# Reworked kernel tail and deeper token gathers: sample rows summed first on the Vector engine, prompt sums split over all eight PSUM banks, completion waits moved between queues

A Trainium2 kernel in raw Bass, reviewed for correctness before it was run.

## The reference

~~~python
import math
import jax, jax.numpy as jnp
from jax import lax
import numpy as np
D_MODEL = 1024
BATCH = 1
SEQ = 512
DEPTH = 1
DEC_BATCH = 1
DEC_SEQ = 32
PAST_LEN = 128
CHUNK = 64
SSM_WIDTH = D_MODEL // 2
SSM_GROUP = 16
SSM_GROUPS = SSM_WIDTH // SSM_GROUP
SSM_STATE = 64
DT_MIN = 1e-3
DT_MAX = 1e-1
POOL_WIDTH = D_MODEL // 2
POOL_WINDOWS = (2, 4, 8, 16)
POOL_GROUPS = len(POOL_WINDOWS)
POOL_GROUP_IN = POOL_WIDTH // POOL_GROUPS
POOL_GROUP_OUT = D_MODEL // POOL_GROUPS
POOL_HIST = max(POOL_WINDOWS) - 1
N_BRANCHES = 2
IN_WIDTH = SSM_WIDTH + POOL_WIDTH + N_BRANCHES * D_MODEL
N_EXPERT_GROUPS = 4
EXPERTS_PER_GROUP = 8
N_EXPERTS = N_EXPERT_GROUPS * EXPERTS_PER_GROUP
TOP_K_INNER = 2
D_EXPERT = D_MODEL // 2
EPS = 1e-6
kernel_name = 'hybrid_s5_pool_hmoe_stream_step'
def _rmsnorm(x, g):
    xf = x.astype(jnp.float32)
    r = lax.rsqrt(jnp.mean(xf * xf, axis=-1, keepdims=True) + EPS)
    return (xf * r * g.astype(jnp.float32)).astype(x.dtype)
def _ssm_discretise(a_re, a_im, log_dt, b_re, b_im):
    lam_re = jnp.minimum(a_re.astype(jnp.float32), -1e-4)
    lam_im = a_im.astype(jnp.float32)
    dt = jnp.exp(log_dt.astype(jnp.float32))[:, None]
    mag = jnp.exp(lam_re * dt)
    ang = lam_im * dt
    abar_re = mag * jnp.cos(ang)
    abar_im = mag * jnp.sin(ang)
    num_re = abar_re - 1.0
    num_im = abar_im
    den = lam_re * lam_re + lam_im * lam_im
    k_re = (num_re * lam_re + num_im * lam_im) / den
    k_im = (num_im * lam_re - num_re * lam_im) / den
    br = b_re.astype(jnp.float32)
    bi = b_im.astype(jnp.float32)
    bbar_re = k_re[..., None] * br - k_im[..., None] * bi
    bbar_im = k_re[..., None] * bi + k_im[..., None] * br
    return abar_re, abar_im, bbar_re, bbar_im
def _scan_combine(e1, e2):
    a1r, a1i, b1r, b1i = e1
    a2r, a2i, b2r, b2i = e2
    ar = a2r * a1r - a2i * a1i
    ai = a2r * a1i + a2i * a1r
    br = a2r * b1r - a2i * b1i + b2r
    bi = a2r * b1i + a2i * b1r + b2i
    return ar, ai, br, bi
def _ssm_branch(u, h0_re, h0_im, abar_re, abar_im, bbar_re, bbar_im, c_re, c_im, d, w_glu_a, w_glu_b):
    b, l, _ = u.shape
    uf = u.astype(jnp.float32).reshape(b, l, SSM_GROUPS, SSM_GROUP)
    bu_re = jnp.einsum('blgp,gnp->blgn', uf, bbar_re)
    bu_im = jnp.einsum('blgp,gnp->blgn', uf, bbar_im)
    h0r = h0_re.astype(jnp.float32)
    h0i = h0_im.astype(jnp.float32)
    bu_re = bu_re.at[:, 0].add(abar_re * h0r - abar_im * h0i)
    bu_im = bu_im.at[:, 0].add(abar_re * h0i + abar_im * h0r)
    a_re = jnp.broadcast_to(abar_re, bu_re.shape)
    a_im = jnp.broadcast_to(abar_im, bu_im.shape)
    _, _, h_re, h_im = lax.associative_scan(_scan_combine, (a_re, a_im, bu_re, bu_im), axis=1)
    y = (jnp.einsum('blgn,gpn->blgp', h_re, c_re.astype(jnp.float32))
         - jnp.einsum('blgn,gpn->blgp', h_im, c_im.astype(jnp.float32))
         + d.astype(jnp.float32) * uf)
    g = jax.nn.gelu(y.reshape(b, l, SSM_WIDTH)).astype(u.dtype)
    out = (g @ w_glu_a) * jax.nn.sigmoid(g @ w_glu_b)
    return out, h_re[:, -1], h_im[:, -1]
def _pool_branch(u, hist, start, pool_w, pool_scale):
    b, l, _ = u.shape
    uf = u.astype(jnp.float32)
    xp = jnp.concatenate([hist.astype(jnp.float32), uf], axis=1)
    cs = jnp.cumsum(xp, axis=1)
    cs0 = jnp.concatenate([jnp.zeros((b, 1, POOL_WIDTH), jnp.float32), cs], axis=1)
    pos = start + jnp.arange(l)
    pooled = []
    for gi, w in enumerate(POOL_WINDOWS):
        c0, c1 = gi * POOL_GROUP_IN, (gi + 1) * POOL_GROUP_IN
        hi = cs0[:, POOL_HIST + 1:, c0:c1]
        lo = cs0[:, POOL_HIST + 1 - w:POOL_HIST + 1 - w + l, c0:c1]
        cnt = jnp.minimum(w, pos + 1).astype(jnp.float32)[None, :, None]
        pooled.append((hi - lo) / cnt)
    pooled = jnp.stack(pooled, axis=2)
    z = (pooled - uf.reshape(b, l, POOL_GROUPS, POOL_GROUP_IN)).astype(u.dtype)
    o = jnp.einsum('blgc,gcd->blgd', z, pool_w).reshape(b, l, D_MODEL) * pool_scale
    return o, xp[:, -POOL_HIST:].astype(u.dtype)
def _hmoe(x, g, w_router_group, w_router_expert, w_gate, w_up, w_down):
    b, l, dm = x.shape
    xn = _rmsnorm(x, g).reshape(b * l, dm)
    n = b * l
    lg = (xn @ w_router_group).astype(jnp.float32)
    pg = jax.nn.softmax(lg, axis=-1)
    grp = jnp.argmax(lg, axis=-1)
    wg = jnp.max(pg, axis=-1)
    le = jnp.einsum('nd,dge->nge', xn, w_router_expert).astype(jnp.float32)
    le_sel = le[jnp.arange(n), grp]
    top_v, top_i = lax.top_k(le_sel, TOP_K_INNER)
    wk = jax.nn.softmax(top_v, axis=-1) * wg[:, None]
    eidx = grp[:, None] * EXPERTS_PER_GROUP + top_i
    combine = jnp.sum(jax.nn.one_hot(eidx, N_EXPERTS, dtype=jnp.float32) * wk[..., None], axis=1)
    y = jnp.zeros((n, dm), jnp.float32)
    for e in range(N_EXPERTS):
        h = jax.nn.silu(xn @ w_gate[e]) * (xn @ w_up[e])
        y = y + combine[:, e:e + 1] * (h @ w_down[e]).astype(jnp.float32)
    return x + y.reshape(b, l, dm).astype(x.dtype)
def setup_inputs(seed: int = 0) -> dict:
    key = jax.random.key(seed)
    ks = jax.random.split(key, 26)
    f32 = jnp.float32
    nrm = lambda k, s, sc: jax.random.normal(k, s, f32) * sc
    n_idx = jnp.arange(SSM_STATE, dtype=f32)
    return {
        'x_prompt': nrm(ks[0], (BATCH, SEQ, D_MODEL), 1.0),
        'x_sample': nrm(ks[1], (DEC_BATCH, DEC_SEQ, D_MODEL), 1.0),
        'state_ssm_re': nrm(ks[2], (DEPTH, DEC_BATCH, SSM_GROUPS, SSM_STATE), 0.1),
        'state_ssm_im': nrm(ks[3], (DEPTH, DEC_BATCH, SSM_GROUPS, SSM_STATE), 0.1),
        'cache_pool': nrm(ks[4], (DEPTH, DEC_BATCH, POOL_HIST, POOL_WIDTH), 1.0),
        'g_mix': 1.0 + nrm(ks[5], (DEPTH, D_MODEL), 0.02),
        'w_in': nrm(ks[6], (DEPTH, D_MODEL, IN_WIDTH), D_MODEL ** -0.5),
        'ssm_a_re': -0.5 + nrm(ks[7], (DEPTH, SSM_GROUPS, SSM_STATE), 0.01),
        'ssm_a_im': math.pi * n_idx + nrm(ks[8], (DEPTH, SSM_GROUPS, SSM_STATE), 0.01),
        'ssm_log_dt': jax.random.uniform(ks[9], (DEPTH, SSM_GROUPS), f32, math.log(DT_MIN), math.log(DT_MAX)),
        'ssm_b_re': nrm(ks[10], (DEPTH, SSM_GROUPS, SSM_STATE, SSM_GROUP), (2 * SSM_GROUP) ** -0.5),
        'ssm_b_im': nrm(ks[11], (DEPTH, SSM_GROUPS, SSM_STATE, SSM_GROUP), (2 * SSM_GROUP) ** -0.5),
        'ssm_c_re': nrm(ks[12], (DEPTH, SSM_GROUPS, SSM_GROUP, SSM_STATE), SSM_STATE ** -0.5),
        'ssm_c_im': nrm(ks[13], (DEPTH, SSM_GROUPS, SSM_GROUP, SSM_STATE), SSM_STATE ** -0.5),
        'ssm_d': nrm(ks[14], (DEPTH, SSM_GROUPS, SSM_GROUP), 1.0),
        'w_glu_a': nrm(ks[15], (DEPTH, SSM_WIDTH, D_MODEL), SSM_WIDTH ** -0.5),
        'w_glu_b': nrm(ks[16], (DEPTH, SSM_WIDTH, D_MODEL), SSM_WIDTH ** -0.5),
        'pool_w': nrm(ks[17], (DEPTH, POOL_GROUPS, POOL_GROUP_IN, POOL_GROUP_OUT), POOL_GROUP_IN ** -0.5),
        'pool_scale': 1.0 + nrm(ks[18], (DEPTH, D_MODEL), 0.02),
        'w_out': nrm(ks[19], (DEPTH, D_MODEL, D_MODEL), D_MODEL ** -0.5),
        'g_ffn': 1.0 + nrm(ks[20], (DEPTH, D_MODEL), 0.02),
        'w_router_group': nrm(ks[21], (DEPTH, D_MODEL, N_EXPERT_GROUPS), D_MODEL ** -0.5),
        'w_router_expert': nrm(ks[22], (DEPTH, D_MODEL, N_EXPERT_GROUPS, EXPERTS_PER_GROUP), D_MODEL ** -0.5),
        'w_exp_gate': nrm(ks[23], (DEPTH, N_EXPERTS, D_MODEL, D_EXPERT), D_MODEL ** -0.5),
        'w_exp_up': nrm(ks[24], (DEPTH, N_EXPERTS, D_MODEL, D_EXPERT), D_MODEL ** -0.5),
        'w_exp_down': nrm(ks[25], (DEPTH, N_EXPERTS, D_EXPERT, D_MODEL), D_EXPERT ** -0.5),
        'g_final': 1.0 + nrm(jax.random.fold_in(key, 99), (D_MODEL,), 0.02),
    }
def reference(x_prompt, x_sample, state_ssm_re, state_ssm_im, cache_pool, g_mix, w_in, ssm_a_re, ssm_a_im,
              ssm_log_dt, ssm_b_re, ssm_b_im, ssm_c_re, ssm_c_im, ssm_d, w_glu_a, w_glu_b, pool_w, pool_scale,
              w_out, g_ffn, w_router_group, w_router_expert, w_exp_gate, w_exp_up, w_exp_down, g_final):
    assert x_sample.shape[1] <= CHUNK
    disc = [_ssm_discretise(ssm_a_re[li], ssm_a_im[li], ssm_log_dt[li], ssm_b_re[li], ssm_b_im[li])
            for li in range(DEPTH)]
    def trunk(x, h_re, h_im, hist, start):
        new_re, new_im, new_hist = [], [], []
        for li in range(DEPTH):
            abar_re, abar_im, bbar_re, bbar_im = disc[li]
            xn = _rmsnorm(x, g_mix[li])
            proj = xn @ w_in[li]
            u_s = proj[..., :SSM_WIDTH]
            u_p = proj[..., SSM_WIDTH:SSM_WIDTH + POOL_WIDTH]
            gate_s = proj[..., SSM_WIDTH + POOL_WIDTH:SSM_WIDTH + POOL_WIDTH + D_MODEL]
            gate_p = proj[..., SSM_WIDTH + POOL_WIDTH + D_MODEL:]
            o_s, hr, hi = _ssm_branch(u_s, h_re[li], h_im[li], abar_re, abar_im, bbar_re, bbar_im,
                                      ssm_c_re[li], ssm_c_im[li], ssm_d[li], w_glu_a[li], w_glu_b[li])
            o_p, nh = _pool_branch(u_p, hist[li], start, pool_w[li], pool_scale[li])
            merged = jax.nn.sigmoid(gate_s) * o_s + jax.nn.sigmoid(gate_p) * o_p
            x = x + merged @ w_out[li]
            x = _hmoe(x, g_ffn[li], w_router_group[li], w_router_expert[li],
                      w_exp_gate[li], w_exp_up[li], w_exp_down[li])
            new_re.append(hr)
            new_im.append(hi)
            new_hist.append(nh)
        return _rmsnorm(x, g_final), jnp.stack(new_re), jnp.stack(new_im), jnp.stack(new_hist)
    bp = x_prompt.shape[0]
    zero_state = jnp.zeros((DEPTH, bp, SSM_GROUPS, SSM_STATE), jnp.float32)
    zero_hist = jnp.zeros((DEPTH, bp, POOL_HIST, POOL_WIDTH), x_prompt.dtype)
    y_prompt, re_p, im_p, hist_p = trunk(x_prompt, zero_state, zero_state, zero_hist, 0)
    y_sample, re_s, im_s, hist_s = trunk(x_sample, state_ssm_re, state_ssm_im, cache_pool, PAST_LEN)
    sd = state_ssm_re.dtype
    cd = cache_pool.dtype
    return (y_prompt, y_sample, re_p.astype(sd), im_p.astype(sd), hist_p.astype(cd),
            re_s.astype(sd), im_s.astype(sd), hist_s.astype(cd))
_drawn_inputs = setup_inputs
def setup_inputs(seed=0):
    import zlib
    import numpy as np
    out = dict(_drawn_inputs(seed))
    spreads = {}
    factors = {'ssm_a_re': 4.435,
     'ssm_c_re': 2.732,
     'pool_scale': 3.183,
     'g_ffn': 3.255,
     'g_final': 2.848}
    for name, (base, spread) in spreads.items():
        noise = np.random.default_rng([zlib.crc32(name.encode()), seed]).standard_normal(out[name].shape)
        drawn = base * np.exp(spread * noise) if base else spread * noise
        out[name] = __import__('jax').numpy.asarray(drawn.astype(out[name].dtype))
    for name, factor in factors.items():
        out[name] = (out[name] * factor).astype(out[name].dtype)
    return out
~~~

## The kernel before

This version passed the check below.

Parts that the change does not touch are left out, as marked.

~~~python
from contextlib import ExitStack
import concourse.bass as bass
from concourse import mybir
ALU = mybir.AluOpType
ACT = mybir.ActivationFunctionType
F32 = mybir.dt.float32
I32 = mybir.dt.int32
X = mybir.AxisListType.X
P = 128
D = 1024
SEQ, DEC = 512, 32
NT = SEQ + DEC
TT = 5
ROWS = [128, 128, 128, 128, 32]
OUT_ORDER = (4, 0, 1, 2, 3)
KD = D // P
L = 8
NC = NT // L
PC = SEQ // L
G, N, Q = 32, 64, 16
NJ = G // 2
HIST = 15
WINDOWS = (2, 4, 8, 16)
NE, EG, EI = 32, 4, 8
F = 512
TILE = 64
EXTRA = (NT + TILE - 1) // TILE - 1
EPS = 1e-6
BIG = 3.0e38
NOV = NE * EXTRA * TILE
SKIP = 16384
HALF = NT // 2
SLOT = 4096
UPW = HIST + SEQ + HIST + DEC
SC = NC - PC
HW = NC + 1
O_W = 0
O_CPOW = 3 * SLOT
O_D = O_CPOW + 2 * NJ * 9 * Q
O_F = O_D + 8 * NT
O_XNT = O_F + SLOT
O_SGS = O_XNT + KD * NT
O_XTOK = O_SGS + 8 * NT
O_GB = O_XTOK + TT * D
O_MISC = O_GB + D
O_USQ = O_MISC + 1728
O_V = O_USQ + G * NC
O_UT = O_V + 4 * NT
O_Z = O_UT + 4 * UPW
O_GC = O_Z + 4 * NT
O_WR = O_GC + 2 * L * P
O_FIN = O_WR + 8 * 36
END = O_FIN + P
O_SGP = O_UC = O_XROW = O_D
O_JUNK0 = O_D + 2 * D
O_PROD = O_D + 2 * D
O_TOEP = O_ST = O_TEMP = O_F
O_MT = O_XNT
O_PARROWS = O_SGS
O_SNAT = O_RATE = O_XTOK
O_HSH = O_RATE + NJ * PC
O_RTMP = O_HSH + 2 * NJ * HW
O_COS, O_SIN = O_XTOK + 4 * D, O_XTOK + 5 * D
O_UPT = O_UT
O_POOLW = O_USQ
O_GT = O_V
O_WIN = O_D + 5 * NT
O_HISTROWS = O_USQ + D
O_X2T = O_GC
O_XG, O_XGT, O_GU = O_XTOK, O_XTOK + 2 * D, O_XTOK + 4 * D
O_SILU, O_H, O_YSB = O_GC, O_GC + 512, O_GC + D
RING = (0, SLOT, O_D, O_F, O_SGS, O_USQ, O_UT, 2 * SLOT, O_CPOW, O_XNT)
EARLY = 7
NS = len(RING)
NP = NE // 2
M_ID, M_PAR, M_HIST, M_PW, M_A4, M_TMP, M_SS, M_FIN, M_TRI, M_INV, M_MASK, M_EB = (
    0, 128, 228, 288, 576, 640, 1120, 1152, 1280, 1408, 1472, 1504)
M_ONES = 1600
TASKS = [(f"xt{i}", "act") for i in range(TT)] + [("par", "dve"), ("u0", "act"), ("ct", "dve")]
# ... lines 80 to 87 left out
NUM = {name: i for i, (name, _) in enumerate(TASKS)}
def emptied_by(owner, i):
    return sum(1 for _, o in TASKS[:i + 1] if o == owner)
def encoder_step(nc, a, out):
    ctx = ExitStack()
    with ctx:
        arena = ctx.enter_context(nc.sbuf_tensor("arena", [P, END], F32))
        ps = ctx.enter_context(nc.psum_tensor("ps", [P, 8, 512], F32))
        x2_rows = nc.dram_tensor("x2_rows", (NT, D), F32).ap()
        y_parts = nc.dram_tensor("y_parts", (4 * NT, F), F32).ap()
        ov_rows = nc.dram_tensor("ov_rows", (NOV, 4), F32).ap()
        kd = nc.dram_tensor("k_taps", (P, 512), F32).ap()
        def sem(name):
            return ctx.enter_context(nc.semaphore(name))
# ... lines 102 to 244 left out
        id_done, val_done, count_done = sem("slot_id_done"), sem("slot_val_done"), sem("count_done")
        rows_ready, slot_w_ready, counts_ready = sem("rows_ready"), sem("slot_w_ready"), sem("counts_ready")
        g_x_in, ov_ready = sem("g_x_in"), sem("overflow_entries_ready")
        outs_done = sem("outs_done")
        xg_in = [sem("xg_in0"), sem("xg_in1")]
        w_arr = [sem(f"expert_w_in{n}") for n in range(NS)]
        xt_done, xt_ready = sem("xg_turned"), sem("xg_t_ready")
        gu_done, gu_copied, gu_turned = sem("gate_up_done"), sem("gate_up_copied"), sem("gate_up_turned")
        silu_ready, h_ready, down_done, y_ready = sem("silu_ready"), sem("h_ready"), sem("down_done"), sem("y_ready")
        y_stored = [sem("y_stored0"), sem("y_stored1")]
        ov_x, ov_w, ov_y = sem("overflow_x_in"), sem("overflow_w_in"), sem("overflow_y_stored")
        ov_put, ov_in, ov_idx = sem("overflow_put"), sem("overflow_table_in"), sem("overflow_rows_ready")
        ov_skip, ov_y_idx = sem("overflow_skip"), sem("overflow_y_row")
        ov_done, ov_seen, y_all = sem("overflow_done"), sem("overflow_seen"), sem("y_all")
        x2_back, y_back = sem("x2_back"), [sem(f"y_back{i}") for i in range(TT)]
        sum_done, squares3, mean3, root3, final_ready = sem("sum_done"), sem("squares3"), sem("mean3"), sem("root3"), sem("final_ready")
        def psum_waits(eng, name):
            eng.wait_ge(psum_ready, NUM[name] + 1)
        experts = [a[f"w_exp_{n}"][0].rearrange("e (p k) n -> e p (k n)", p=P) for n in ("gate", "up", "down")]
        def w_slot(s, k):
            return slot(s).rearrange("p (k n) -> p k n", k=k)
        def expert_w(e, kind):
            l = 3 * e + kind
            return ring[l % NS].rearrange("p (k n) -> p k n", k=4 if kind == 2 else KD), w_arr[l % NS], 16 * (l // NS + 1)
        def overflow(eng, body, first=None):
            any_extra = eng.value_load(table[0:1, NE * EXTRA:NE * EXTRA + 1], min_val=0, max_val=1)
            count = eng.alloc_register()
            eng.reg_mov(count, 1)
            with eng.If(any_extra > 0):
                if first is not None:
                    first()
                with eng.Fori(0, NE * EXTRA) as i:
                    used = eng.value_load(table[0:1, bass.ds(i, 1)], min_val=0, max_val=1)
# ... lines 278 to 282 left out
        def _(sp):
            def x_rows_in(i):
                return a["x_prompt"][0, i * P:(i + 1) * P] if i < 4 else a["x_sample"][0]
            for i in range(TT):
                sp.dma_start(x_tok[:ROWS[i], i, :], x_rows_in(i)).then_inc(x_in[i], 16)
# ... lines 288 to 295 left out
            stream_in(0)
            for r, name in enumerate(("ssm_c_re", "ssm_c_im")):
                src = a[name][0].rearrange("(h j g) q n -> g h j q n", h=2, g=2)
                dst = c_in.rearrange("p (r h g n) -> p r h g n", r=2, h=2, g=2)
# ... lines 300 to 302 left out
            stream_in(1)
            for r, name in enumerate(("ssm_b_re", "ssm_b_im")):
                sp.dma_start(b_in[:, r], a[name][0].rearrange("(j g) n q -> (g n) j q", g=2)).then_inc(b_loaded, 16)
            stream_in(2)
# ... lines 307 to 312 left out
            sp.wait_ge(emptied["dve"], emptied_by("dve", NUM["fin"]))
            for n, name in enumerate(("re_p", "im_p", "re_s", "im_s")):
                sp.dma_start(out[name].rearrange("a b (j g) n -> (a b j) (g n)", g=2),
                             fin_rows[16 * n:16 * n + 16, :]).then_inc(outs_done, 16)
# ... lines 317 to 322 left out
            sp.wait_ge(emptied["act"], emptied_by("act", NUM["hist"]))
            for n, name in enumerate(("hist_p", "hist_s")):
                sp.dma_start(out[name][0, 0], hist_rows[:, n * 512:n * 512 + 512]).then_inc(hist_out, 16)
            psum_waits(sp, stream[4][2])
            stream_in(7)
            psum_waits(sp, "gp7")
            stream_in(8)
            def load(l):
                sp.dma_start(ring[l % NS], experts[l % 3][l // 3]).then_inc(w_arr[l % NS], 16)
            sp.wait_ge(merged, 8)
            psum_waits(sp, "po7")
            sp.wait_ge(emptied["dve"], emptied_by("dve", NUM["po7"]))
            sp.wait_ge(hist_out, 32)
            for l in range(EARLY):
                load(l)
            sp.wait_ge(out_done, 2 * TT)
            for l in range(EARLY, NS):
                load(l)
            for l in range(NS, 3 * NE):
                e, kind = divmod(l - NS, 3)
                if kind == 2:
                    sp.wait_ge(down_done, e + 1)
                else:
                    sp.wait_ge(gu_done, e + 1)
                load(l)
            sp.wait_ge(x2_stored, 16 * TT)
            sp.wait_ge(down_done, NE - 3)
            sp.dma_start(ring[6].rearrange("p (i d) -> p i d", i=4),
                         x2_rows[0:SEQ].rearrange("(i p) d -> p i d", p=P)).then_inc(x2_back, 16)
            sp.wait_ge(gu_done, NE - 2)
            sp.dma_start(x2_end[4][0:DEC], x2_rows[SEQ:NT]).then_inc(x2_back, 16)
            sp.wait_ge(counts_ready, 1)
            def more(i, n):
                sp.wait_ge(ov_done, n)
                for kind in range(3):
                    src = experts[kind][bass.ds(i // EXTRA, 1)].rearrange("o p n -> (o p) n")
                    sp.dma_start(ring[kind], src).then_inc(ov_w, 16)
            overflow(sp, more)
            sp.wait_ge(y_all, 1)
            for i in range(TT):
                src = y_parts[4 * i * P:4 * (i * P + ROWS[i])].rearrange("(t k) n -> t (k n)", k=4)
                sp.dma_start(y_end[i][:ROWS[i]], src).then_inc(y_back[i], 16)
            for i in range(TT):
                sp.wait_ge(final_ready, i + 1)
                dst = out["y_prompt"][0, i * P:(i + 1) * P] if i < 4 else out["y_sample"][0]
                sp.dma_start(dst, x2_end[i][:ROWS[i]]).then_inc(outs_done, 16)
            sp.wait_ge(hist_out, 32)
            sp.wait_ge(outs_done, 16 * (4 + TT))
        @block.gpsimd
        def _(pool):
            done = [0]
            def step(ins):
                done[0] += 1
                ins.then_inc(step_pool, 1)
                pool.wait_ge(step_pool, done[0])
            step(pool.memset(ident, 0.0))
            pool.affine_select(out=ident, in_=ident, compare_op=ALU.not_equal, fill=1.0, base=0,
                               pattern=[[-1, P]], channel_multiplier=1).then_inc(consts, 1)
            step(pool.memset(diag16, 0.0))
# ... lines 382 to 386 left out
            step(pool.affine_select(out=tri, in_=tri, compare_op=ALU.is_gt, fill=0.0, base=0,
                                    pattern=[[1, P]], channel_multiplier=-1))
            for gi, w in enumerate(WINDOWS):
                for c in range(HIST):
                    last = pool.memset(inv[:, gi, c:c + 1], 1.0 / min(w, c + 1))
# ... lines 392 to 411 left out
            pool.wait_ge(h_ready_y, 2)
            for gi, w in enumerate(WINDOWS):
                pool.wait_ge(emptied["act"], emptied_by("act", NUM[f"up{gi}"]))
                pool.wait_ge(halo_ready, 2)
# ... lines 416 to 436 left out
            pool.iota(slot_no, pattern=[[0, 2], [1, TILE]], base=0, channel_multiplier=0,
                      allow_small_or_imprecise_dtypes=True)
            pool.iota(prefer, pattern=[[-1, NE]], base=NE, channel_multiplier=0, allow_small_or_imprecise_dtypes=True)
            pool.iota(ebase, pattern=[[EXTRA * TILE, NE]], base=0, channel_multiplier=0,
                      allow_small_or_imprecise_dtypes=True)
            pool.iota(row_no, pattern=[[4 * P, TT], [2, 2]], base=1, channel_multiplier=4,
                      allow_small_or_imprecise_dtypes=True)
            pool.iota(skip_row, pattern=[[0, 1]], base=SKIP, channel_multiplier=4, allow_small_or_imprecise_dtypes=True)
            step(pool.memset(half_less_1, -1.0))
            pool.memset(half_less_1[64:P], 0.0).then_inc(route_consts, 1)
            for n, i in enumerate(OUT_ORDER):
                pool.wait_ge(x2_ready, 2 * n + 2)
                pool.dma_start(x2_rows[i * P:i * P + ROWS[i]], x_tok[:ROWS[i], i, :]).then_inc(x2_stored, 16)
            def gather(j):
                pool.indirect_dma_start(
                    out=xg[j % 2], out_offset=None, in_=x2_rows,
                    in_offset=bass.IndirectOffsetOnAxis(ap=x_row[:, j:j + 1], axis=0),
                    bounds_check=NT - 1, oob_is_err=False).then_inc(xg_in[j % 2], 16)
            pool.wait_ge(x2_stored, 16 * TT)
            pool.wait_ge(rows_ready, 1)
            for j in range(2):
                gather(j)
            for e in range(NE):
                if e % 2 == 0 and 2 <= e // 2 + 1 < NP:
                    pool.wait_ge(xt_done, e // 2)
                    gather(e // 2 + 1)
                pool.wait_ge(y_ready, e + 1)
                pool.indirect_dma_start(
                    out=y_parts, out_offset=bass.IndirectOffsetOnAxis(ap=y_row[:, e:e + 1], axis=0),
                    in_=y_sb[e % 2], in_offset=None, bounds_check=4 * NT - 1, oob_is_err=False).then_inc(y_stored[e % 2], 16)
            for par in range(2):
                pool.wait_ge(y_stored[par], 16 * NP)
            pool.wait_ge(counts_ready, 1)
            pool.sem_inc(ov_done, 1)
            def put_entries():
                pool.wait_ge(ov_ready, 1)
                for i in range(TT):
                    for k in range(2):
                        pool.indirect_dma_start(
                            out=ov_rows, out_offset=bass.IndirectOffsetOnAxis(ap=ov_row[:ROWS[i], i, k:k + 1], axis=0),
                            in_=ov_entry[:ROWS[i], i, k, :], in_offset=None,
                            bounds_check=NOV - 1, oob_is_err=False).then_inc(ov_put, 16)
                pool.wait_ge(ov_put, 16 * 2 * TT)
            def more(i, n):
                for half in range(2):
                    pool.dma_start(ov_tab[half * TILE:(half + 1) * TILE], ov_rows[bass.ds(i * TILE, TILE), :]).then_inc(ov_in, 16)
                pool.wait_ge(ov_idx, n)
                pool.sem_inc(ov_seen, 1)
                pool.indirect_dma_start(
                    out=xg[0][0:TILE], out_offset=None, in_=x2_rows,
                    in_offset=bass.IndirectOffsetOnAxis(ap=ov_x_row[0:TILE], axis=0),
                    bounds_check=NT - 1, oob_is_err=False).then_inc(ov_x, 16)
                pool.wait_ge(y_ready, n + NE)
                pool.sem_inc(ov_seen, 1)
                pool.indirect_dma_start(
                    out=y_parts, out_offset=bass.IndirectOffsetOnAxis(ap=ov_y_row, axis=0),
                    in_=y_sb[0], in_offset=None, bounds_check=4 * NT - 1, oob_is_err=False).then_inc(ov_y, 16)
                pool.wait_ge(ov_y, n * 16)
                pool.sem_inc(ov_done, 1)
            overflow(pool, more, put_entries)
            pool.sem_inc(y_all, 1)
        @block.scalar
        def _(act):
            def load(dst, src, s):
                act.dma_start(dst, src).then_inc(s, 16)
            def emptying(ins):
                ins.then_inc(emptied["act"], 1)
            load(g_b, a["g_mix"][0:1].to_broadcast((P, D)), g_in)
            par_dst = [(0, "ssm_a_re"), (16, "ssm_a_im"), (32, "state_ssm_re"), (48, "state_ssm_im")]
            for r, name in par_dst:
                src = a[name][0] if name[:3] == "ssm" else a[name][0, 0]
                load(par_rows[r:r + 16, :], src.rearrange("(j g) n -> j (g n)", g=2), small_in)
            load(dt_rows, a["ssm_log_dt"][0].rearrange("(j g) -> j g", g=2), small_in)
            load(par_rows[80:84, :], a["ssm_d"][0].rearrange("(b g) q -> b (g q)", b=4), small_in)
            load(par_rows[84:92, :], a["pool_scale"][0].rearrange("(m p) -> m p", p=P), small_in)
            load(par_rows[92:100, :], a["g_ffn"][0].rearrange("(k p) -> k p", p=P), small_in)
            load(cache_rows, a["cache_pool"][0, 0], small_in)
            act.wait_ge(ss_ready, 1)
            act.activation(misc(M_SS + 24, 1), rstd[:, 0:1], ACT.Sqrt)
            def square(i):
                act.wait_ge(x_in[i], 16)
                if i:
                    act.wait_ge(squares, i)
                act.activation(junk0[:ROWS[i]], x_tok[:ROWS[i], i, :], ACT.Square,
                               accum_out=ss[:ROWS[i], i:i + 1]).then_inc(squares, 1)
            square(0)
            for i in range(TT):
                if i + 1 < TT:
                    square(i + 1)
                act.wait_ge(mean_sq, i + 1)
                act.activation(rstd[:ROWS[i], i:i + 1], ss[:ROWS[i], i:i + 1], ACT.Sqrt).then_inc(root, 1)
            for i in range(TT):
                psum_waits(act, f"xt{i}")
# ... lines 530 to 532 left out
            def halves(ap):
                return ap.rearrange("p (h t) -> p h t", h=2)
            def evacuate(name, dst, func):
                psum_waits(act, name)
# ... lines 537 to 583 left out
            def square(n, half):
# ... lines 585 to 588 left out
                act.activation(junk1[:ROWS[i], half * F:(half + 1) * F], x_tok[:ROWS[i], i, half * F:(half + 1) * F],
                               ACT.Square, accum_out=(ss, ss2)[half][:ROWS[i], i:i + 1]).then_inc(squares2, 1)
            def turned_out(n, half):
                r = ROWS[OUT_ORDER[n]]
# ... lines 593 to 597 left out
            def root_out(n):
                i = OUT_ORDER[n]
                act.wait_ge(mean2, n + 1)
                act.activation(rstd[:ROWS[i], i:i + 1], ss[:ROWS[i], i:i + 1], ACT.Sqrt).then_inc(root2, 1)
            def exps_out(n):
                i = OUT_ORDER[n]
                r = ROWS[i]
                act.wait_ge(neg_ready, n + 1)
                if n:
                    act.wait_ge(val_ready, n)
                act.activation(exps[:r], lgt[:r, 0:EG], ACT.Exp, bias=neg_g[:r], accum_out=e_sum[:r]).then_inc(exp_ready, 1)
                act.activation(e_2[:r], m_2[:r], ACT.Exp, bias=neg_1[:r]).then_inc(exp_ready, 1)
                act.activation(misc(M_SS + 24, 1), misc(M_ID, 1), ACT.Sqrt if n + 1 < TT else ACT.Silu)
            for n in range(TT):
                square(n, 0)
# ... lines 613 to 622 left out
            act.wait_ge(squares2, 2 * TT)
            load(g_b, a["g_final"].rearrange("(o d) -> o d", o=1).to_broadcast((P, D)), g_in)
            def gate_up_out(par, done, scale):
                act.wait_ge(gu_done, done)
                act.activation(gu_rows[par], ps[:, 2 + par, :], ACT.Copy, scale=scale).then_inc(gu_copied, 1)
            def gate(par, turned):
                act.wait_ge(gu_turned, turned)
                src = ps[:, 4 + par, :].rearrange("p (k t) -> p k t", k=4)
                act.activation(silu[par], src[:, :, 0:TILE], ACT.Silu).then_inc(silu_ready, 1)
            act.wait_ge(slot_w_ready, 1)
            for e in range(NE):
                if e >= 2:
                    act.wait_ge(gu_turned, e - 1)
                gate_up_out(e % 2, e + 1, slot_w[:, 1, e:e + 1])
                if e >= 2:
                    act.wait_ge(h_ready, e - 1)
                gate(e % 2, e + 1)
            act.wait_ge(counts_ready, 1)
            def more(i, n):
                act.wait_ge(ov_idx, n)
                gate_up_out(0, n + NE, ov_tab[:, 2:3])
                gate(0, n + NE)
            overflow(act, more)
            act.activation(misc(M_SS + 24, 1), misc(M_ID, 1), ACT.Sqrt)
            for i in range(TT):
                act.wait_ge(sum_done, i + 1)
                if i:
                    act.wait_ge(squares3, i)
                act.activation(junk2[:ROWS[i]].rearrange("p (h n) -> p h n", h=2), ps[:ROWS[i], 2 * (i % 4):2 * (i % 4) + 2, :],
                               ACT.Square, accum_out=ss[:ROWS[i], i:i + 1]).then_inc(squares3, 1)
                act.wait_ge(mean3, i + 1)
                act.activation(rstd[:ROWS[i], i:i + 1], ss[:ROWS[i], i:i + 1], ACT.Sqrt).then_inc(root3, 1)
        @block.vector
        def _(dve):
            done = [0]
            def step(ins):
                done[0] += 1
                ins.then_inc(step_dve, 1)
                dve.wait_ge(step_dve, done[0])
            def tt(out_, x0, x1, op):
                step(dve.tensor_tensor(out_, x0, x1, op))
            def ts(out_, x0, s0, op0, s1=None, op1=None):
                if op1 is None:
                    step(dve.tensor_scalar(out_, x0, s0, None, op0))
                else:
                    step(dve.tensor_scalar(out_, x0, s0, s1, op0, op1))
            def stt(out_, x0, s0, x1, op0, op1):
# ... lines 670 to 677 left out
            taken = [0]
            def empty(ins, read=False):
                taken[0] += 1
                ins.then_inc(emptied["dve"], 1)
                if read:
                    dve.wait_ge(emptied["dve"], taken[0])
            step(dve.memset(ss, 1.0))
            dve.memset(rstd, 1.0).then_inc(ss_ready, 1)
            dve.wait_ge(small_in, 16 * 9)
            for g in range(2):
# ... lines 688 to 690 left out
            for i in range(TT):
                r = ROWS[i]
                mean, root_i = ss[:r, i:i + 1], rstd[:r, i:i + 1]
                dve.wait_ge(squares, i + 1)
                dve.tensor_scalar(mean, mean, 1.0 / D, EPS, ALU.mult, ALU.add).then_inc(mean_sq, 1)
# ... lines 696 to 700 left out
                dve.scalar_tensor_tensor(out=xn_row[i % 2][:r], in0=x_tok[:r, i, :], scalar=root_i,
                                         in1=g_b[:r], op0=ALU.mult, op1=ALU.mult).then_inc(xn_ready, 1)
            psum_waits(dve, "par")
            pp = pair(NUM["par"])
            step(dve.tensor_copy(prm, pp[:, 0, 0:100]))
# ... lines 706 to 893 left out
            def scan_half(f):
# ... lines 895 to 899 left out
                for part in range(2):
                    dve.tensor_tensor_scan(flat[part], flat[2], flat[part], 0.0, ALU.mult, ALU.add).then_inc(scanned, 1)
                dve.wait_ge(scanned, 8 * f + 2)
                dve.tensor_tensor(held, v_re, s_j, ALU.mult).then_inc(scanned, 1)
# ... lines 904 to 966 left out
            def residual(n, half):
# ... lines 968 to 970 left out
                if r == P:
                    x_i = x_tok[:, i, half * F:(half + 1) * F]
                    dve.tensor_tensor(x_i, ps[:, 2 * (n % 2) + half, :], x_i, ALU.add).then_inc(x2_ready, 1)
                else:
                    for g in (2 * half, 2 * half + 1):
# ... lines 976 to 1076 left out
            dve.sem_inc(slot_w_ready, 1)
            def x_out(par, turned, t=P):
                dve.wait_ge(xt_done, turned)
                src = ps[:, 0:2, :].rearrange("p h (k t) -> p (h k) t", k=4)
                dve.tensor_tensor(xg_t[par][:, :, 0:t], src[:, :, 0:t], g_x.unsqueeze(2).to_broadcast((P, KD, t)),
# ... lines 1082 to 1090 left out
            ts(best[0:1], best[0:1], float(TILE), ALU.is_gt)
            dve.tensor_copy(table[:, NE * EXTRA:NE * EXTRA + 1], best[0:1]).then_inc(counts_ready, 1)
            dve.wait_ge(counts_ready, 1)
            tt(ov_mul, onehot, ebase.unsqueeze(1).unsqueeze(1).to_broadcast((P, TT, 2, NE)), ALU.mult)
            step(dve.tensor_reduce(ov_f, ov_mul, X, ALU.add))
# ... lines 1096 to 1101 left out
            step(dve.tensor_copy(ov_entry[:, :, :, 1], weight))
            dve.tensor_copy(ov_entry[:, :, :, 2], rstd.unsqueeze(2).to_broadcast((P, TT, 2))).then_inc(ov_ready, 1)
            def hidden(par, ready):
                dve.wait_ge(silu_ready, ready)
                src = ps[:, 4 + par, :].rearrange("p (k t) -> p k t", k=4)
                dve.tensor_tensor(h[par], src[:, :, TILE:2 * TILE], silu[par], ALU.mult).then_inc(h_ready, 1)
            def result(par, done, scale):
                dve.wait_ge(down_done, done)
                dve.tensor_scalar(y_sb[par], ps[:, 6 + par, :], scale, None, ALU.mult).then_inc(y_ready, 1)
            for e in range(NE):
                if e >= 2:
                    dve.wait_ge(down_done, e - 1)
                hidden(e % 2, e + 1)
                if e % 2 == 0 and e + 2 < NE:
                    j = e // 2 + 1
                    if j >= 2:
                        dve.wait_ge(gu_done, 2 * j - 2)
                    x_out(j % 2, j + 1)
                if e >= 2:
                    dve.wait_ge(y_stored[e % 2], 16 * (e // 2))
                result(e % 2, e + 1, slot_w[:, 0, e:e + 1])
            def more(i, n):
                dve.wait_ge(ov_in, n * 32)
                dve.tensor_scalar(ov_unused, ov_tab[:, 0:1], 0.0, skip_row, ALU.is_equal, ALU.mult).then_inc(ov_skip, 1)
                dve.wait_ge(ov_skip, n)
                dve.scalar_tensor_tensor(out=ov_y_row, in0=ov_tab[:, 0:1], scalar=half_less_1, in1=ov_unused,
                                         op0=ALU.add, op1=ALU.add).then_inc(ov_y_idx, 1)
                dve.wait_ge(ov_y_idx, n)
                dve.tensor_scalar(ov_x_row, ov_y_row, 2, None, ALU.logical_shift_right).then_inc(ov_idx, 1)
                x_out(0, n + NP, TILE)
                hidden(0, n + NE)
                result(0, n + NE, ov_tab[:, 1:2])
            overflow(dve, more)
            dve.wait_ge(g_in, 32)
            for i in range(TT):
                r = ROWS[i]
                dve.wait_ge(squares3, i + 1)
                mean, root_i = ss[:r, i:i + 1], rstd[:r, i:i + 1]
                dve.tensor_scalar(mean, mean, 1.0 / D, EPS, ALU.mult, ALU.add).then_inc(mean3, 1)
                dve.wait_ge(mean3, i + 1)
                dve.wait_ge(root3, i + 1)
                inverse_root(mean, root_i)
                halves_of = [x.rearrange("p (h n) -> p h n", h=2) for x in (x2_end[i][:r], g_b[:r])]
                dve.scalar_tensor_tensor(out=halves_of[0], in0=ps[:r, 2 * (i % 4):2 * (i % 4) + 2, :], scalar=root_i,
                                         in1=halves_of[1], op0=ALU.mult, op1=ALU.mult).then_inc(final_ready, 1)
        @block.tensor
        def _(pe):
            def begin(name):
                i = NUM[name]
                if i >= 4:
                    owner = TASKS[i - 4][1]
                    pe.wait_ge(emptied[owner], emptied_by(owner, i - 4))
                return pair(i)
            def end(ins):
                ins.then_inc(psum_ready, 1)
            pe.wait_ge(consts, 1)
            for i in range(TT):
                dst, r = begin(f"xt{i}"), ROWS[i]
                pe.wait_ge(xn_ready, i + 1)
                for k in range(KD):
                    last = pe.transpose(dst[:, k // 4, (k % 4) * P:(k % 4) * P + r],
                                        xn_row[i % 2][:r, k * P:(k + 1) * P], ident[0:r, 0:r])
                end(last)
            pe.wait_ge(small_in, 16 * 9)
            pe.wait_ge(dt_ready, 2)
            dst = begin("par")
            pe.transpose(dst[:, 0, 0:100], par_rows, ident[0:100, 0:100])
            for g in range(4):
                last = pe.transpose(dst[:, 0, 128 + 15 * g:143 + 15 * g], cache_rows[:, g * P:(g + 1) * P],
                                    ident[0:HIST, 0:HIST])
            end(last)
            pe.wait_ge(emptied["act"], emptied_by("act", NUM["xt4"]))
            def project(name, w, rhs, m, kk):
                dst = begin(name)
                for hh in range(2):
                    for k in range(kk):
                        last = pe.matmul(dst[:, hh, 0:HALF], w[:, k, m * P:(m + 1) * P],
                                         rhs[:, k, hh * HALF:(hh + 1) * HALF], start=(k == 0), stop=(k == kk - 1))
                end(last)
            def arrived(b):
                pe.wait_ge(w_stream[b % 3], 16 * (b // 3 + 1))
                return w_slot(b % 3, 4 if b in (6, 7) else 8)
            w = arrived(0)
            project("u0", w, xn_t, 0, KD)
            pe.wait_ge(c_loaded, 16 * 8)
            dst = begin("ct")
            for n in range(4):
                last = pe.transpose(dst[:, 0, n * P:(n + 1) * P], c_in[:, n * P:(n + 1) * P], ident)
            end(last)
            for m in range(1, 4):
# ... lines 1192 to 1308 left out
            pe.wait_ge(merged, 8)
            def out_part(n, part):
                i, half = OUT_ORDER[n], part // 4
                for k in (2 * (part % 4), 2 * (part % 4) + 1):
# ... lines 1313 to 1394 left out
            slot_values(TT - 1)
            def turn_x(par, rows):
                blocks = xg[par].rearrange("t (q k) -> t k q", k=KD)
                for k in range(KD):
# ... lines 1399 to 1401 left out
                    else:
                        last = pe.matmul(*turned, start=True, stop=True)
                last.then_inc(xt_done, 1)
            def gate_up(par, x_t, w_gate, w_up):
                for k in range(KD):
                    for n, w in enumerate((w_gate, w_up)):
                        last = pe.matmul(ps[n * TILE:(n + 1) * TILE, 2 + par, :], x_t[:, k, :], w[:, k, :],
                                         start=(k == 0), stop=(k == KD - 1))
                last.then_inc(gu_done, 1)
            def turn_gate_up(par):
                blocks = gu_rows[par].rearrange("t (q k) -> t k q", k=4)
                for k in range(4):
                    last = pe.transpose(ps[:, 4 + par, k * P:(k + 1) * P], blocks[:, k, :], ident)
                last.then_inc(gu_turned, 1)
            def down(par, w_down):
                for k in range(4):
                    for half in range(2):
# ... lines 1419 to 1421 left out
            def weights(e, kind):
                view, arrived_at, count = expert_w(e, kind)
                pe.wait_ge(arrived_at, count)
                return view
            pe.wait_ge(xg_in[0], 16)
            turn_x(0, P)
            pe.wait_ge(rows_ready, 1)
            pe.wait_ge(before_ready, TT)
            pe.matmul(ps[:, 7, 256:256 + NE], ones, before, start=True, stop=True).then_inc(count_done, 1)
            for e in range(NE + 1):
                if e < NE:
# ... lines 1433 to 1435 left out
                    gate_up(e % 2, xg_t[e // 2 % 2][:, :, e % 2 * TILE:(e % 2 + 1) * TILE], weights(e, 0), weights(e, 1))
                    if e % 2 and e + 1 < NE:
                        j = e // 2 + 1
                        pe.wait_ge(xg_in[j % 2], 16 * (j // 2 + 1))
                        turn_x(j % 2, P)
                if e:
# ... lines 1442 to 1446 left out
                    if e == 2:
                        pe.wait_ge(counts_ready, 1)
                    down((e - 1) % 2, weights(e - 1, 2))
                if e < NE:
# ... lines 1451 to 1454 left out
            pe.wait_ge(y_ready, NE)
            pe.wait_ge(counts_ready, 1)
            def more(i, n):
                pe.wait_ge(ov_x, n * 16)
                turn_x(0, TILE)
                pe.wait_ge(xt_ready, n + NP)
                pe.wait_ge(ov_w, n * 48)
                gate_up(0, xg_t[0][:, :, 0:TILE], ring[0].rearrange("p (k n) -> p k n", k=KD),
                        ring[1].rearrange("p (k n) -> p k n", k=KD))
                pe.wait_ge(gu_copied, n + NE)
                turn_gate_up(0)
                pe.wait_ge(h_ready, n + NE)
                down(0, ring[2].rearrange("p (k n) -> p k n", k=4))
            overflow(pe, more)
            pe.wait_ge(x2_back, 32)
            for i in range(TT):
                r = ROWS[i]
                pe.wait_ge(y_back[i], 16)
                if i >= 4:
                    pe.wait_ge(final_ready, i - 3)
                for half in range(2):
                    parts = (x2_end[i][:r, half * F:(half + 1) * F], y_end[i][:r, half * F:(half + 1) * F],
                             y_end[i][:r, D + half * F:D + (half + 1) * F])
                    for n, part in enumerate(parts):
                        last = pe.matmul(ps[:r, 2 * (i % 4) + half, :], ident[0:r, 0:r], part, start=(n == 0), stop=(n == 2))
                last.then_inc(sum_done, 1)
_INS = ["x_prompt", "x_sample", "state_ssm_re", "state_ssm_im", "cache_pool", "g_mix", "w_in", "ssm_a_re",
        "ssm_a_im", "ssm_log_dt", "ssm_b_re", "ssm_b_im", "ssm_c_re", "ssm_c_im", "ssm_d", "w_glu_a", "w_glu_b",
        "pool_w", "pool_scale", "w_out", "g_ffn", "w_router_group", "w_router_expert", "w_exp_gate", "w_exp_up",
        "w_exp_down", "g_final"]
_OUTS = [("y_prompt", (1, SEQ, D)), ("y_sample", (1, DEC, D)), ("re_p", (1, 1, G, N)), ("im_p", (1, 1, G, N)),
         ("hist_p", (1, 1, HIST, 512)), ("re_s", (1, 1, G, N)), ("im_s", (1, 1, G, N)), ("hist_s", (1, 1, HIST, 512))]
def kernel(**inputs):
    import numpy as _np
    import concourse.bacc as _bacc
    from concourse import mybir as _mybir
    from concourse.bass_utils import run_bass_kernel_spmd as _run
    nc = _bacc.Bacc("TRN2", target_bir_lowering=False, num_devices=1)
    arrays, args, outs = {}, {}, {}
    for name in _INS:
        arr = _np.ascontiguousarray(inputs[name])
        arrays[f"in_{name}"] = arr
        args[name] = nc.dram_tensor(f"in_{name}", arr.shape, _mybir.dt.from_np(arr.dtype), kind="ExternalInput").ap()
    for name, shape in _OUTS:
        outs[name] = nc.dram_tensor(f"out_{name}", shape, F32, kind="ExternalOutput").ap()
    encoder_step(nc, args, outs)
    r = _run(nc, [arrays], core_ids=[0])
    return tuple(r.results[0][f"out_{name}"] for name, _ in _OUTS)
~~~

## The change

The change shortens the end of the kernel. The 32 sample rows are finished first, added on the Vector engine in SBUF, while TensorE puts the residual rows of the four prompt tiles into their own PSUM bank pairs before the expert results come back. The wait for the scattered expert results moves from the Pool queue to the SP queue and into the overflow branch. Token gathers are issued earlier, and the last three early weight loads are held until the first two gathers have landed.

~~~diff
--- before.py
+++ after.py
@@ -12,8 +12,9 @@
 NT = SEQ + DEC
 TT = 5
 ROWS = [128, 128, 128, 128, 32]
 OUT_ORDER = (4, 0, 1, 2, 3)
+END_ORDER = (4, 0, 1, 2, 3)
 KD = D // P
 L = 8
 NC = NT // L
 PC = SEQ // L
@@ -256,9 +257,9 @@
         ov_put, ov_in, ov_idx = sem("overflow_put"), sem("overflow_table_in"), sem("overflow_rows_ready")
         ov_skip, ov_y_idx = sem("overflow_skip"), sem("overflow_y_row")
         ov_done, ov_seen, y_all = sem("overflow_done"), sem("overflow_seen"), sem("y_all")
         x2_back, y_back = sem("x2_back"), [sem(f"y_back{i}") for i in range(TT)]
-        sum_done, squares3, mean3, root3, final_ready = sem("sum_done"), sem("squares3"), sem("mean3"), sem("root3"), sem("final_ready")
+        sample_sum, sum_done, squares3, mean3, root3, final_ready = sem("sample_sum"), sem("sum_done"), sem("squares3"), sem("mean3"), sem("root3"), sem("final_ready")
         def psum_waits(eng, name):
             eng.wait_ge(psum_ready, NUM[name] + 1)
         experts = [a[f"w_exp_{n}"][0].rearrange("e (p k) n -> e p (k n)", p=P) for n in ("gate", "up", "down")]
         def w_slot(s, k):
@@ -335,8 +336,10 @@
             sp.wait_ge(hist_out, 32)
             for l in range(EARLY):
                 load(l)
             sp.wait_ge(out_done, 2 * TT)
+            for par in range(2):
+                sp.wait_ge(xg_in[par], 16)
             for l in range(EARLY, NS):
                 load(l)
             for l in range(NS, 3 * NE):
                 e, kind = divmod(l - NS, 3)
@@ -358,13 +361,15 @@
                     src = experts[kind][bass.ds(i // EXTRA, 1)].rearrange("o p n -> (o p) n")
                     sp.dma_start(ring[kind], src).then_inc(ov_w, 16)
             overflow(sp, more)
             sp.wait_ge(y_all, 1)
-            for i in range(TT):
+            for par in range(2):
+                sp.wait_ge(y_stored[par], 16 * NP)
+            for i in END_ORDER:
                 src = y_parts[4 * i * P:4 * (i * P + ROWS[i])].rearrange("(t k) n -> t (k n)", k=4)
                 sp.dma_start(y_end[i][:ROWS[i]], src).then_inc(y_back[i], 16)
-            for i in range(TT):
-                sp.wait_ge(final_ready, i + 1)
+            for n, i in enumerate(END_ORDER):
+                sp.wait_ge(final_ready, n + 1)
                 dst = out["y_prompt"][0, i * P:(i + 1) * P] if i < 4 else out["y_sample"][0]
                 sp.dma_start(dst, x2_end[i][:ROWS[i]]).then_inc(outs_done, 16)
             sp.wait_ge(hist_out, 32)
             sp.wait_ge(outs_done, 16 * (4 + TT))
@@ -453,23 +458,25 @@
                     in_offset=bass.IndirectOffsetOnAxis(ap=x_row[:, j:j + 1], axis=0),
                     bounds_check=NT - 1, oob_is_err=False).then_inc(xg_in[j % 2], 16)
             pool.wait_ge(x2_stored, 16 * TT)
             pool.wait_ge(rows_ready, 1)
-            for j in range(2):
+            for j in range(3):
+                if j == 2:
+                    pool.wait_ge(xt_done, 1)
                 gather(j)
             for e in range(NE):
-                if e % 2 == 0 and 2 <= e // 2 + 1 < NP:
-                    pool.wait_ge(xt_done, e // 2)
-                    gather(e // 2 + 1)
+                j = e // 2 + 3
+                if e % 2 == 0 and j < NP:
+                    pool.wait_ge(xt_done, j - 1)
+                    gather(j)
                 pool.wait_ge(y_ready, e + 1)
                 pool.indirect_dma_start(
                     out=y_parts, out_offset=bass.IndirectOffsetOnAxis(ap=y_row[:, e:e + 1], axis=0),
                     in_=y_sb[e % 2], in_offset=None, bounds_check=4 * NT - 1, oob_is_err=False).then_inc(y_stored[e % 2], 16)
-            for par in range(2):
-                pool.wait_ge(y_stored[par], 16 * NP)
-            pool.wait_ge(counts_ready, 1)
-            pool.sem_inc(ov_done, 1)
             def put_entries():
+                for par in range(2):
+                    pool.wait_ge(y_stored[par], 16 * NP)
+                pool.sem_inc(ov_done, 1)
                 pool.wait_ge(ov_ready, 1)
                 for i in range(TT):
                     for k in range(2):
                         pool.indirect_dma_start(
@@ -492,8 +499,9 @@
                     out=y_parts, out_offset=bass.IndirectOffsetOnAxis(ap=ov_y_row, axis=0),
                     in_=y_sb[0], in_offset=None, bounds_check=4 * NT - 1, oob_is_err=False).then_inc(ov_y, 16)
                 pool.wait_ge(ov_y, n * 16)
                 pool.sem_inc(ov_done, 1)
+            pool.wait_ge(counts_ready, 1)
             overflow(pool, more, put_entries)
             pool.sem_inc(y_all, 1)
         @block.scalar
         def _(act):
@@ -643,16 +651,21 @@
                 gate_up_out(0, n + NE, ov_tab[:, 2:3])
                 gate(0, n + NE)
             overflow(act, more)
             act.activation(misc(M_SS + 24, 1), misc(M_ID, 1), ACT.Sqrt)
-            for i in range(TT):
-                act.wait_ge(sum_done, i + 1)
-                if i:
-                    act.wait_ge(squares3, i)
-                act.activation(junk2[:ROWS[i]].rearrange("p (h n) -> p h n", h=2), ps[:ROWS[i], 2 * (i % 4):2 * (i % 4) + 2, :],
-                               ACT.Square, accum_out=ss[:ROWS[i], i:i + 1]).then_inc(squares3, 1)
-                act.wait_ge(mean3, i + 1)
-                act.activation(rstd[:ROWS[i], i:i + 1], ss[:ROWS[i], i:i + 1], ACT.Sqrt).then_inc(root3, 1)
+            for n, i in enumerate(END_ORDER):
+                r = ROWS[i]
+                if n:
+                    act.wait_ge(sum_done, n)
+                    act.wait_ge(squares3, n)
+                    src = ps[:r, 2 * i:2 * i + 2, :]
+                else:
+                    act.wait_ge(sample_sum, 2)
+                    src = x2_end[i][:r].rearrange("p (h n) -> p h n", h=2)
+                act.activation(junk2[:r].rearrange("p (h n) -> p h n", h=2), src,
+                               ACT.Square, accum_out=ss[:r, i:i + 1]).then_inc(squares3, 1)
+                act.wait_ge(mean3, n + 1)
+                act.activation(rstd[:r, i:i + 1], ss[:r, i:i + 1], ACT.Sqrt).then_inc(root3, 1)
         @block.vector
         def _(dve):
             done = [0]
             def step(ins):
@@ -1132,19 +1145,26 @@
                 hidden(0, n + NE)
                 result(0, n + NE, ov_tab[:, 1:2])
             overflow(dve, more)
             dve.wait_ge(g_in, 32)
-            for i in range(TT):
+            dve.wait_ge(x2_back, 32)
+            last = END_ORDER[0]
+            dve.wait_ge(y_back[last], 16)
+            for k in range(2):
+                x_i = x2_end[last][:ROWS[last]]
+                dve.tensor_tensor(x_i, x_i, y_end[last][:ROWS[last], k * D:(k + 1) * D], ALU.add).then_inc(sample_sum, 1)
+                dve.wait_ge(sample_sum, k + 1)
+            for n, i in enumerate(END_ORDER):
                 r = ROWS[i]
-                dve.wait_ge(squares3, i + 1)
+                dve.wait_ge(squares3, n + 1)
                 mean, root_i = ss[:r, i:i + 1], rstd[:r, i:i + 1]
                 dve.tensor_scalar(mean, mean, 1.0 / D, EPS, ALU.mult, ALU.add).then_inc(mean3, 1)
-                dve.wait_ge(mean3, i + 1)
-                dve.wait_ge(root3, i + 1)
+                dve.wait_ge(mean3, n + 1)
+                dve.wait_ge(root3, n + 1)
                 inverse_root(mean, root_i)
-                halves_of = [x.rearrange("p (h n) -> p h n", h=2) for x in (x2_end[i][:r], g_b[:r])]
-                dve.scalar_tensor_tensor(out=halves_of[0], in0=ps[:r, 2 * (i % 4):2 * (i % 4) + 2, :], scalar=root_i,
-                                         in1=halves_of[1], op0=ALU.mult, op1=ALU.mult).then_inc(final_ready, 1)
+                x_i, g_i = (x.rearrange("p (h n) -> p h n", h=2) for x in (x2_end[i][:r], g_b[:r]))
+                dve.scalar_tensor_tensor(out=x_i, in0=ps[:r, 2 * i:2 * i + 2, :] if n else x_i, scalar=root_i,
+                                         in1=g_i, op0=ALU.mult, op1=ALU.mult).then_inc(final_ready, 1)
         @block.tensor
         def _(pe):
             def begin(name):
                 i = NUM[name]
@@ -1466,19 +1486,20 @@
                 pe.wait_ge(h_ready, n + NE)
                 down(0, ring[2].rearrange("p (k n) -> p k n", k=4))
             overflow(pe, more)
             pe.wait_ge(x2_back, 32)
-            for i in range(TT):
-                r = ROWS[i]
+            def add(i, part, first, end):
+                for half in range(2):
+                    last = pe.matmul(ps[:, 2 * i + half, :], ident, part[:, half * F:(half + 1) * F], start=first, stop=end)
+                return last
+            for i in END_ORDER[1:]:
+                if i == 3:
+                    pe.wait_ge(y_all, 1)
+                add(i, x2_end[i], True, False)
+            for i in END_ORDER[1:]:
                 pe.wait_ge(y_back[i], 16)
-                if i >= 4:
-                    pe.wait_ge(final_ready, i - 3)
-                for half in range(2):
-                    parts = (x2_end[i][:r, half * F:(half + 1) * F], y_end[i][:r, half * F:(half + 1) * F],
-                             y_end[i][:r, D + half * F:D + (half + 1) * F])
-                    for n, part in enumerate(parts):
-                        last = pe.matmul(ps[:r, 2 * (i % 4) + half, :], ident[0:r, 0:r], part, start=(n == 0), stop=(n == 2))
-                last.then_inc(sum_done, 1)
+                add(i, y_end[i][:, 0:D], False, False)
+                add(i, y_end[i][:, D:2 * D], False, True).then_inc(sum_done, 1)
 _INS = ["x_prompt", "x_sample", "state_ssm_re", "state_ssm_im", "cache_pool", "g_mix", "w_in", "ssm_a_re",
         "ssm_a_im", "ssm_log_dt", "ssm_b_re", "ssm_b_im", "ssm_c_re", "ssm_c_im", "ssm_d", "w_glu_a", "w_glu_b",
         "pool_w", "pool_scale", "w_out", "g_ffn", "w_router_group", "w_router_expert", "w_exp_gate", "w_exp_up",
         "w_exp_down", "g_final"]
~~~

## The check

The check is the build for the chip, then a run in the instruction-level simulator with its race detector on. The run must end, and the outputs must be finite and agree with the reference within bounds. The ways it can end:

A. it passes
B. a data race: two accesses to the same memory (SBUF, PSUM or DRAM) that nothing orders, a PSUM bank conflict among them
C. a semaphore race: a wait that different increments can meet, or an increment or clear that is not ordered with a wait and can change what the wait sees
D. deadlock or hang: instructions wait on each other for ever, whether the build finds the cycle, the simulator stops, or the run times out
E. NaN or inf turns up in an output or on the way
F. wrong values: finite, but they differ from the reference by more than the check allows
G. a read of memory that was never written or still holds another tile's data, or an access out of bounds
H. the build refuses the kernel: no space, an operand or instruction that the hardware rules do not allow, or a check of the builder such as low-precision accumulation
I. the chip stops the program with an error

## The review, before the run

**Gathers.** `gather(j)` overwrites `xg[j % 2]`, last read by turn j-2, which brings `xt_done` to j-1. Gather 2 waits for 1, and the loop waits for `j - 1`, so no buffer is overwritten early. Trips e = 0, 2, ..., 24 issue j = 3..15, so all 16 gathers are issued once.

**Deadlock through the deeper gather.** At even e, Pool now waits for `xt_done >= e//2 + 2`, which PE reaches in its trip e+1. The vector engine runs `x_out(j % 2, j + 1)` with the same threshold before `result(e)`. Pool's following `y_ready >= e + 1` therefore already implied the new wait. PE trip e+1 needs gather e//2+1, issued at Pool trip e-4 or in the prologue, and scatters only from earlier trips. There is no cycle.

**SP hold on `xg_in[par] >= 16`.** Gathers 0 and 1 need only `x2_stored` and `rows_ready`. Loads 7..9 serve experts 2 and 3, so routing does not depend on them. Gather 2 follows PE's own wait on gather 0, and gather 3 likewise on gather 1. The value 16 can only be met by the first gather of each parity.

**`y_all` no longer implies stored scatters.** SP adds `y_stored[par] >= 16 * NP`, which is 256 per parity and equals 16 scatters of 16. The Trainium skill's DMA page says only the full increment shows that the data landed, and this wait asks for the full total. Same-parity scatters are chained by the vector engine's `y_stored` wait. Overflow scatters are covered by `pool.wait_ge(ov_y, n * 16)` before `y_all`.

**Overflow branch.** `put_entries` waits for both parities and then raises `ov_done` to 1. SP's first `more` has n = 1, and each trip adds one, so the counts match. Reuse of `y_sb[0]` follows `ov_in`, which is issued after those waits. `counts_ready` still precedes the table read. Without overflow nobody waits on `ov_done`.

**PSUM reuse.** Prompt tile i uses banks 2i and 2i+1.
- `pe.wait_ge(y_ready, NE)` frees all banks after the main loop.
- In overflow, banks 0-5 are free after PE's own `xt_ready`, `gu_copied` and `h_ready` waits.
- Bank 6 may still be read by `result`, and `if i == 3: pe.wait_ge(y_all, 1)` closes that.
- Each bank gets one `start=True` matmul, and no other group touches it before the two y parts. The skill's PSUM page limits the clear to that bank.

**Sample path.** The vector engine waits for `x2_back` 32 and `y_back[4]` 16, then orders its two in-place adds with `sample_sum`. ACT waits for 2. The final in-place multiply waits for `squares3` and `root3`. Operands start at partition 0 and only rows 0-31 are touched.

**Index bookkeeping.** Trip n = 0 takes tile 4, and trip n >= 1 takes tile n-1. PE's nth `sum_done` is tile n-1, so `sum_done >= n` is right. SP stores tile `END_ORDER[n]` after `final_ready >= n + 1`. No i = 4 PSUM index is evaluated, since both uses are conditional on n.

**x2_end overwritten.** PE's reads of tile i precede its `sum_done`, then ACT's square, then the vector write.

**Numerics.** The same three fp32 terms are added, and the norm is unchanged.

**Least trusted place.** The addresses of `junk2`, `y_end` and `x2_end[4]` are not shown. ACT's first `junk2` write now follows `sample_sum` instead of `sum_done`. The chain `y_ready`, `y_all`, `y_stored`, `y_back[4]`, `sample_sum` still places it after all expert work and scatters. The old code already held the `y_end` and `x2_end` tiles 1 to 4 live together during the first `junk2` write, so for those no new overlap appears.

Chances: A 89%, B 4%, C 2%, D 2%, E 0.5%, F 1%, G 0.5%, H 0.5%, I 0.5%.

Forecast: A

## The result

The version passed the check. It also gave the right result on a Trainium2 chip.

## Which parts matter

Each of these was run through the same check:

- the change without its part at lines 496 to 654 (from `overflow(pool, more, put_entries)`) of the kernel before: deadlocked ("DeadlockException: Deadlock detected! / simulate(): machine quiescent with 6 timeline(s) still parked — deadlock: /   core 0 I-1455: parked on SemWait { wait: SyncWait { sync_type: semaphore, id: 215, ant_name: Some("sum_done"), wait_mode: sem_ge_imm, wait_value: Some(5), wait_reg: None }, receive_overhead_ns: 4 }")
- the change without its part at lines 1136 to 1480 (from `for i in range(TT):`) of the kernel before: deadlocked ("DeadlockException: Deadlock detected! / simulate(): machine quiescent with 33 timeline(s) still parked — deadlock: /   core 0 I-1437: parked on DeviceAcquire { device: Engine { engine: Activation, component: WAIT_STAGE }, role: OTHER, parts: DeviceParts { mask: 65535, mode: 0 } }")

## Why

The tail holds because TensorE, ScalarE, VectorE and SP were renumbered together and the counts agree.

**Sums.** The new PE loop runs over `END_ORDER[1:]`, which is four tiles, so `sum_done` reaches 4. ACT takes trip n = 0 from SBUF after `act.wait_ge(sample_sum, 2)`. It then waits for `sum_done >= n` with n = 1..4, where trip n is prompt tile n-1.

Two runs show that these halves belong together:
- Without the part at lines 496 to 654, ACT keeps its old loop, whose fifth trip waits for `sum_done` 5. PE's new code raises it four times and then ends. The message names that wait and that value. The part also holds Pool's moved `counts_ready` wait, which this run does not test separately. By the code that wait is implied, because `y_ready` increments follow `dve.wait_ge(counts_ready, 1)` on the vector engine.
- Without the part at lines 1136 to 1480, nothing raises `sample_sum`, and ACT's first end trip waits for 2. The old vector loop first waits for `squares3` 1, which ACT raises only after that wait. The old PE loop's fifth trip waits for `final_ready` 1, which the vector engine raises later still. The message shows an instruction parked on the Activation wait stage. That `sample_sum` is behind it is read from the code.

**Sample tile.** Each in-place add is followed by `dve.wait_ge(sample_sum, k + 1)`. The Trainium skill's VectorE page says consecutive operations on that engine do not make a read after a write safe, so dropping the wait would leave the second add exposed (not run).

**PSUM.** Five tiles of two banks would need ten; there are eight. Moving the sample to SBUF gives each prompt tile its own pair, `2 * i + half`. Eight groups can then stay open between the residual pass and the expert pass, and each bank gets one `start=True`. The skill's PSUM page confines that clear to one bank on trn2.

Reuse after the expert work is ordered by `y_ready >= NE`. After an overflow trip, `result` may still be reading bank 6. `if i == 3: pe.wait_ge(y_all, 1)` covers it, because Pool waits for `y_ready` n + NE before `y_all`. Without that line PE could write the bank during the read, and only when overflow is taken (not run).

**Scattered results.** `y_all` no longer means the scatters have landed. SP now waits for `16 * NP` = 256 on each parity, which is 16 scatters of 16. Dropping it would let the `y_parts` reads start early (not run). The overflow branch makes the same waits in `put_entries` before `ov_done` becomes 1, the value SP's first overflow trip needs.

**Gathers.** The prologue issues j = 0, 1, 2 and the trips e = 0, 2, ..., 24 issue j = 3..15. From j = 2 on, gather j waits for `xt_done >= j - 1`, so the reader of `xg[j % 2]` is finished. At trip e this is a count of e//2 + 2, reached in PE trip e+1 by a turn issued ahead of `down` for e. Pool's next wait, `y_ready >= e + 1`, needs that `down` anyway.

SP's `xg_in[par] >= 16` is unambiguous, because gather 2 is issued only after PE has passed its own wait on gather 0, and gather 3 only after its wait on gather 1.

**Not settled.** No run isolates the gather, weight-load or `y_stored` changes. Nothing shows whether the run took the overflow branch. The addresses of `junk2`, `y_end` and `x2_end[4]` are in left-out lines; for them the pass under the race detector is the evidence.

## On a chip

The run on a Trainium2 chip gave the right result, which covers that input and that timing. A simulator pass would leave real DMA timing open; the skill's DMA page says only the full increment shows that a transfer landed, and the code waits for full totals on `y_stored`, `x2_back` and `xg_in`. Nothing shown says that the overflow branch ran on the chip.

## The review in hindsight

The review was right. The deciding step was the index bookkeeping, "PE's nth `sum_done` is tile n-1, so `sum_done >= n` is right", together with the sample path's "ACT waits for 2". The first run with a part left out stops at the `sum_done` handoff by its message; the second stops, by the code, at the `sample_sum` handoff.

It also put the `y_all` change in the right light by noting that the name no longer implied stored scatters, and then found the 256 on each parity that replaces it. It found the bank 6 hazard and the line that closes it.

It named the unseen addresses as least trusted and argued from what the old code already kept live together. That is an inference rather than a check of addresses, and the pass is consistent with it.

## What to carry to other kernels

When a loop that several engines walk together is reordered or loses a trip, recount every semaphore on every engine. Here leaving out either of the two parts that were run deadlocked; by the code, each stopped on a count that the other side did not raise. When a completion wait moves off the engine that raises a later flag, list every reader of that flag and check that each one that relies on the transfers is ordered after a wait for the full DMA total.
